# A change to a kernel

A Trainium2 kernel in raw Bass. Each change is traced through the code before it is run; then its result is given, and at the end why.

## The inputs

From the reference program:

~~~python
D_MODEL = 1024
BATCH = 1
SEQ = 512
DEPTH = 1
GRID_W = 64
CTX_LEN = 256
N_MIXERS = 4
EPS = 1e-6
N_MOD = 6
FNET_GROUPS = 4
FNET_GROUP_DIM = D_MODEL // FNET_GROUPS
NA_HEADS = 16
NA_HEAD_DIM = D_MODEL // NA_HEADS
NA_WIN_ROWS = 8
NA_WIN_COLS = 16
SG_CHUNK = 128
SG_GROUPS = 4
SG_DIM = D_MODEL
SG_GROUP_DIM = SG_DIM // SG_GROUPS
ATT_HEADS = 16
ATT_KV_HEADS = 4
ATT_GROUP = ATT_HEADS // ATT_KV_HEADS
ATT_HEAD_DIM = D_MODEL // ATT_HEADS
ATT_Q_BLOCK = 128
ROPE_THETA = 10000.0
FFN_DIM = 2816
FFN_CONV = 3
MIX_WIDTH = D_MODEL
RWKV_WIDTH = MIX_WIDTH // 2
POOL_WIDTH = MIX_WIDTH - RWKV_WIDTH
HEAD_SIZE = 64
N_HEADS = RWKV_WIDTH // HEAD_SIZE
D_DECAY_LORA = max(32, int(round(1.8 * RWKV_WIDTH ** 0.5 / 32)) * 32)
D_AAA_LORA = max(32, int(round(1.8 * RWKV_WIDTH ** 0.5 / 32)) * 32)
D_GATE_LORA = max(32, int(round(0.6 * RWKV_WIDTH ** 0.8 / 32)) * 32)
POOL_WINDOWS = (2, 4, 8, 16)
N_POOL_GROUPS = len(POOL_WINDOWS)
RWKV_COLS = sum(SPLIT_SIZES[:6])
def setup_inputs(seed=0):
    out = dict(first_inputs(seed))
    for name, value in second_inputs(seed + 1).items():
        if name != "x":
            out[name + "_2"] = value
    return out
def setup_inputs(seed=0):
    import zlib
    import numpy as np
    out = dict(_drawn_inputs(seed))
    spreads = {}
    factors = {'b_mod': 4.217,
     'g_norm_mix': 8.0,
     'g_norm_ffn': 7.515,
     'b_ffn_conv': 38.191,
     'w_lora_up_2': 7.835,
     'a0_2': 4.908,
     'ln_b_2': 8.0,
     'k_k_2': 3.08}
    for name, (base, spread) in spreads.items():
        noise = np.random.default_rng([zlib.crc32(name.encode()), seed]).standard_normal(out[name].shape)
        drawn = base * np.exp(spread * noise) if base else spread * noise
        out[name] = jnp.asarray(drawn.astype(out[name].dtype))
    for name, factor in factors.items():
        out[name] = (out[name] * factor).astype(out[name].dtype)
    return out
~~~

## The kernel

This version passes the check below. Parts that the changes do not touch are left out, as marked.

~~~python
from contextlib import ExitStack
import numpy as np
import concourse.bass as bass
from concourse import mybir
P = 128
T = 512
D = 1024
KT = D // P
F = 2816
FT = F // P
TT_ = T // P
FG = 256
NCOS = T // 2 + 2
NSIN = T // 2
NF = NCOS + NSIN
RW = 512
HS = 64
PAIRS = RW // P
CH = 64
NCH = T // CH
NCP = NCH // 2
EPS = 1e-6
GN_EPS = 64e-5
L2_EPS = 1e-12
KAPPA = float(np.exp(-0.5))
# ... lines 26 to 32 stand in the diff
U_UP0 = U_FNET + KT
U_DN0 = U_UP0 + 2 * FT
U_UP1 = U_DN0 + FT
U_DN1 = U_UP1 + 2 * FT
U_IN = U_DN1 + FT
U_OUT = U_IN + len(IN_STARTS)
U_UP2 = U_OUT + KT
U_DN2 = U_UP2 + 2 * FT
# ... lines 41 to 44 left out
Y_ORDER = sorted([("y_out", m + 1, m) for m in range(KT - Y_POOL)] + [("y_out_pool", m + 1, KT - Y_POOL + m) for m in range(Y_POOL)],
                 key=lambda y: y[1] * (9 if y[0] == "y_out_pool" else 5))
# ... lines 47 to 55 left out
NCONST = 3 * P + len(WINDOWS) * PADW
NMASK = 4 * P + len(LEVELS) * P + P
INVERT = range(2, len(LEVELS) + 1)
LAST = len(LEVELS)
# ... lines 60 to 65 stand in the diff
        if i < 2 * KT:
            n = i % 7
        elif i < 5 * KT:
# ... lines 69 to 75 left out
        last[n] = i
# ... lines 77 to 79 left out
        self.bank, self.MB, self.MK, self.TT, self.T = bank, MB, MK, TT, T
        self.U, self.X, self.AA, self.BT, self.KT, self.VT = U, X, AA, BT, KT, VT
        self.MT, self.GH, self.S, self.RP, self.y, self.ysq, self.OV, self.sd = MT, GH, S, RP, y, ysq, OV, sd
# ... lines 83 to 111 left out
def build(nc, a_vec, a_const, a_mask, a_x, a_xt, a_cs, a_wmod, a_w, a_lora, a_pool, out):
# ... lines 113 to 115 left out
    MUL, ADD, SUB, MAX = ALU.mult, ALU.add, ALU.subtract, ALU.max
    with ExitStack() as ctx:
# ... lines 118 to 123 left out
        def view(name, shape, offset, dt=f32):
            return nc.alloc_sbuf_tensor_at(name, shape, dt, offset=offset)
        def fresh(name, shape, dt=f32):
            return view(name, shape, reserve(int(np.prod(shape[1:]))), dt)
# ... lines 128 to 137 left out
        hid_hi = view("hid_hi", [P, FT * T], o_hid, f32r)
        hid_lo = view("hid_lo", [P, FT * T], o_hid + 4 * FT * T, f32r)
        o_misc = reserve(3 * D)
        o_acc = reserve(D)
        o_sums = reserve(2 * T)
        sumsq = view("sumsq", [P, T], o_sums)
        o_rstd = o_sums + 4 * T
        rstd = view("rstd", [P, T], o_rstd)
# ... lines 146 to 148 left out
        small = fresh("small", [P, 64])
        assert place[0] <= nc.sbuf_usable_end, (place[0], nc.sbuf_usable_end)
        ident, ones, bones = const[:, 0:P], const[:, P:2 * P], const[:, 2 * P:3 * P]
        inv_count = const[:, 3 * P:]
        c_silu, gain, sh_dc = small[:, 0:8], small[:, 8:16], small[:, 16:24]
        x_ss, gain2, one_minus_ka, g_both = small[:, 24:28], small[:, 28:36], small[:, 36:40], small[:, 40:48]
        y_dc, g_mid2 = small[:, 48:56], small[:, 56:64]
        def v(name, i=0, n=1):
            return vec[:, VEC[name] + i:VEC[name] + i + n]
# ... lines 158 to 169 left out
        mid_sq = view("mid_sq", [P, T], o_hid + 4 * KT * T)
# ... lines 171 to 183 left out
        o_tb = o_misc + 4 * 4 * T
        def tiles(name, first, n=1):
            return view(name, [P, n, T], o_hid + 4 * T * first)
        rAR = view("rAR", [P, 2, PAIRS, T], o_hid)
        rA, rR = rAR[:, 0, :, :], rAR[:, 1, :, :]
# ... lines 189 to 204 stand in the diff
            def w(name, shape):
                return view(f"{name}{n}", shape, places[name])
# ... lines 207 to 223 left out
        ps = ctx.enter_context(nc.psum_tensor("ps", [P, 8, T], f32))
        sems = {}
        def sem(name):
            if name not in sems:
                sems[name] = ctx.enter_context(nc.semaphore(name))
            return sems[name]
# ... lines 230 to 239 left out
        unit_used = sem("unit_used")
# ... lines 241 to 243 left out
        def step_waits(eng, p):
            def on(sems_, steps):
# ... lines 246 to 252 stand in the diff
        @block.sync
        def _(sp):
            sp.dma_start(vec[:, :], a_vec).then_inc(sem("loaded_vec"), 16)
            for t in range(TT_):
                sp.dma_start(x_tok[:, t, :], a_x[t * P:(t + 1) * P, :]).then_inc(sem(f"loaded_x{t}"), 16)
            sp.dma_start(cs_raw[:, :, :], a_cs).then_inc(sem("loaded_cs"), 16)
            sp.dma_start(const[:, :], a_const).then_inc(sem("loaded_const"), 16)
            def load_unit(u):
                if u >= RING:
                    sp.wait_ge(lo_done, u - RING + 1)
                sp.dma_start(raw[:, u % RING, :], a_w[u]).then_inc(raw_full[u % RING], 16)
# ... lines 264 to 302 left out
            sp.wait_ge(sem("chan_mm"), KT)
# ... lines 304 to 311 left out
            sp.wait_ge(sem("mod_mm"), 6)
            sp.dma_start(lora[:, :, :], a_lora[:, 0:2, :]).then_inc(sem("loaded_lora"), 16)
            sp.dma_start(g_lora[:, :], a_lora[:, 2, :]).then_inc(sem("loaded_lora"), 16)
# ... lines 315 to 321 stand in the diff
            for ready, n, m in Y_ORDER:
                sp.wait_ge(sem(ready), n)
                sp.dma_start(out[m * P:(m + 1) * P, :], act_out[:, m, :]).then_inc(sem("stored"), 16)
            sp.wait_ge(sem("stored"), 16 * KT)
        @block.gpsimd
        def _(pool):
            def low(u, slot):
                pool.wait_ge(hi_done, u + 1)
                nc.gpsimd.tensor_tensor(w_lo[:, slot, :], raw[:, slot, :], w_hi[:, slot, :].bitcast(f32), SUB).then_inc(lo_done, 1)
# ... lines 331 to 344 left out
            def sum_squares(stage):
                s = ffn_sems(stage)
                for m in range(1, KT):
                    pool.wait_ge(s["nx_sq"], m + 1)
                    if m > 1:
                        pool.wait_ge(s["nx_sum"], m - 1)
                    nc.gpsimd.tensor_tensor(sumsq[:, :], sq_buf[:, 0, :] if m == 1 else sumsq[:, :], sq_buf[:, m, :], ADD).then_inc(s["nx_sum"], 1)
# ... lines 352 to 355 left out
            low_through(U_IN + AHEAD - 1, U_OUT)
            u_next = U_OUT
            def pooling(g, win):
                def step(ins):
                    n_chain[0] += 1
# ... lines 361 to 367 stand in the diff
                while k < win:
                    dst = pool_b if src is not pool_b else pool_c
                    step(nc.gpsimd.tensor_tensor(dst[:, PADW:], src[:, PADW:], src[:, PADW - k:PADW + T - k], ADD))
                    src, k = dst, 2 * k
                inv = inv_count[:, g * PADW:(g + 1) * PADW]
                step(nc.gpsimd.tensor_tensor(src[:, PADW:2 * PADW], src[:, PADW:2 * PADW], inv, MUL))
                step(nc.gpsimd.tensor_tensor(src[:, 2 * PADW:], src[:, 2 * PADW:], inv[:, PADW - 1:PADW].to_broadcast([P, T - PADW]), MUL))
# ... lines 375 to 381 stand in the diff
                pool.wait_ge(sem("pool_chain"), n_chain[0])
            for g in range(len(WINDOWS) - 1):
                pooling(g, WINDOWS[g])
            n_step = [0, 0]
            def pair(p):
# ... lines 387 to 394 left out
                def joining(n):
# ... lines 396 to 399 left out
                    for c in range(NCP):
                        ins = nc.gpsimd.tensor_tensor(b.X[:, c, :, :], b.MB[:, c, 0:2, :], mask_lv[:, n - 1:n, :].to_broadcast([P, 2, P]), MUL)
# ... lines 402 to 428 left out
            pool.wait_ge(ffn_sems(2)["rstd"], 1)
# ... lines 430 to 432 left out
        def _(act):
            def after(s, n):
                act.wait_ge(s, n)
# ... lines 436 to 444 left out
            def chain(ins):
                n_chain[0] += 1
                ins.then_inc(a_chain, 1)
                act.wait_ge(a_chain, n_chain[0])
# ... lines 449 to 453 left out
            nc.scalar.activation(x_ss, x_ss, ACT.Sqrt, bias=v("eps"), scale=1.0 / D).then_inc(sem("x_sd"), 1)
# ... lines 455 to 477 left out
            def squares(s_new, s_sq, m, dst, ready=None):
# ... lines 479 to 481 left out
                nc.scalar.activation(dst, xT[:, m, :], ACT.Square).then_inc(s_sq, 1)
            def x0_square(m):
                squares(sem("x0_new"), sem("x0_sq"), m, sumsq[:, :] if m == 0 else sq_buf[:, m, :])
            for m in range(KT):
                high_n(U_FNET + m + AHEAD)
                if m >= SQ_LAG:
# ... lines 488 to 497 stand in the diff
                    after(sem("a_lo"), m - 1)
                nc.scalar.activation(a_buf[:, m % 2, :], t_buf[:, m % 2, :], ACT.Identity, bias=mod(SH2, m), scale=gain2[:, m:m + 1]).then_inc(sem("a_new"), 1)
                after(sem("a_new"), m + 1)
                nc.scalar.activation(act_hi[:, m, :], a_buf[:, m % 2, :], ACT.Copy).then_inc(sem("a_hi"), 1)
            def ffn(stage, u_up, u_dn):
                s = ffn_sems(stage)
                def up_pair(i, first):
                    for q in range(2):
                        j = 2 * i + q
                        for h in range(2):
                            off = u_up + 2 * q + h + AHEAD
                            high(4 * i + off, off % RING, i + off // RING)
                        if stage == 0:
                            act.wait_ge(unit_used, u_up + 2 * j + 1)
                            if not first:
                                act.wait_ge(s["hid_lo"], j - 1)
                            nc.scalar.activation(g_buf[:, q, :], ps[:, 2 * q, :], ACT.Identity, bias=b_conv(j), scale=tap(1, j)).then_inc(s["c1"], 1)
                        act.wait_ge(s["act_in"], j + 1)
                        nc.scalar.activation(g_buf[:, q, :], g_buf[:, q, :], ACT.Silu).then_inc(s["silu"], 1)
                        act.wait_ge(s["hid"], j + 1)
                        nc.scalar.activation(hid_hi[:, bass.ds(j * T, T)], g_buf[:, q, :], ACT.Copy).then_inc(s["hid_hi"], 1)
                up_pair(0, True)
                with act.Fori(1, FT // 2) as i:
                    up_pair(i, False)
                for kt in range(FT - 1):
                    high_n(u_dn + kt + AHEAD)
# ... lines 524 to 527 left out
            def next_input(s, m, g):
                after(s["x_new"], m + 1)
                nc.scalar.activation(act_hi[:, m, :], xT[:, m, :], ACT.Copy, scale=v(g, m)).then_inc(s["nx_hi"], 1)
                if m == KT - 1:
                    high_n(U_IN + AHEAD - 1)
                nc.scalar.activation(sq_buf[:, m, :], xT[:, m, :], ACT.Square).then_inc(s["nx_sq"], 1)
            after(sem("wm_used"), 5 * KT)
            ffn(0, U_UP0, U_DN0)
            s0 = ffn_sems(0)
            after(sem("g_both"), 1)
            for m in range(KT):
                after(s0["x_new"], m + 1)
                nc.scalar.activation(act_hi[:, m, :], xT[:, m, :], ACT.Copy, scale=g_both[:, m:m + 1]).then_inc(s0["nx_hi"], 1)
# ... lines 541 to 581 stand in the diff
                b = sets[p % 2]
                def did(name, ins):
# ... lines 584 to 651 left out
            act.wait_ge(vector_step[1], at(VE_STEPS, PAIRS - 1, "out"))
            mix_hi(PAIRS - 1)
            for m in range(KT):
                if m:
                    high_n(U_OUT + m + AHEAD)
# ... lines 657 to 663 stand in the diff
                nc.scalar.activation(act_out[:, m, :], xT[:, m, :], ACT.Copy, scale=v("g_last", m)).then_inc(sem("y_gained"), 1)
            for m in range(KT):
                squares(s2["x_new"], s2["nx_sq"], m, sumsq[:, :] if m == 0 else sq_buf[:, m, :])
# ... lines 667 to 673 stand in the diff
            count = {}
            def chain(ins, name=None):
                s = v_chain if name is None else sem(name)
                count[name] = count.get(name, 0) + 1
                ins.then_inc(s, 1)
                ve.wait_ge(s, count[name])
            def tt(o, a, b, op, name=None):
                chain(nc.vector.tensor_tensor(o, a, b, op), name)
            def stt(o, a, s, b, op0, op1, name=None):
                chain(nc.vector.scalar_tensor_tensor(o, a, s, b, op0, op1), name)
            def tsc(o, a, s1, s2, op0, op1, name=None):
                chain(nc.vector.tensor_scalar(o, a, s1, s2, op0, op1), name)
# ... lines 686 to 743 left out
            def x0_sum(m):
                after(sem("x0_sq"), m + 1)
                tt(sumsq[:, :], sumsq[:, :], sq_buf[:, m, :], ADD, "x0_sum")
            for m in range(KT):
# ... lines 748 to 755 left out
                if m > SQ_LAG:
                    x0_sum(m - SQ_LAG)
                if m == KT - 1:
                    x0_sum(KT - SQ_LAG)
                after(unit_used, U_FNET + m + 1)
# ... lines 761 to 770 stand in the diff
            for m in range(KT):
                if m >= 2:
                    after(sem("a_new"), m - 1)
                tt(t_buf[:, m % 2, :], xT[:, m, :], rstd[:, :], MUL, "t_new")
# ... lines 775 to 777 left out
            def ffn(stage, u_up):
                s = ffn_sems(stage)
                def tap(k, j):
                    return vec[:, bass.ds(VEC["conv"] + k * FT + j, 1)]
                def up_pair(i, first):
                    for q in range(2):
                        j = 2 * i + q
                        gate, val, g, u_ = ps[:, 2 * q, :], ps[:, 2 * q + 1, :], g_buf[:, q, :], u_buf[:, q, :]
                        if stage == 0:
                            ve.wait_ge(s["c1"], j + 1)
                            nc.vector.scalar_tensor_tensor(g[:, 1:T], gate[:, 0:T - 1], tap(0, j), g[:, 1:T], MUL, ADD).then_inc(s["c2"], 1)
                            ve.wait_ge(s["c2"], j + 1)
                            nc.vector.scalar_tensor_tensor(g[:, 0:T - 1], gate[:, 1:T], tap(2, j), g[:, 0:T - 1], MUL, ADD).then_inc(s["act_in"], 1)
                            ve.wait_ge(s["silu"], j + 1)
                            ve.wait_ge(unit_used, u_up + 2 * j + 2)
                            nc.vector.tensor_tensor(g, val, g, MUL).then_inc(s["hid"], 1)
                        else:
                            ve.wait_ge(unit_used, u_up + 2 * j + 1)
                            if not first:
                                ve.wait_ge(s["hid_lo"], j - 1)
                            nc.vector.tensor_tensor(g, gate, rstd[:, :], MUL).then_inc(s["act_in"], 1)
                            ve.wait_ge(unit_used, u_up + 2 * j + 2)
                            nc.vector.tensor_tensor(u_, val, rstd[:, :], MUL).then_inc(s["val_read"], 1)
                            ve.wait_ge(s["silu"], j + 1)
                            ve.wait_ge(s["val_read"], j + 1)
                            nc.vector.tensor_tensor(g, g, u_, MUL).then_inc(s["hid"], 1)
                        ve.wait_ge(s["hid_hi"], j + 1)
                        nc.vector.tensor_tensor(hid_lo[:, bass.ds(j * T, T)], g, hid_hi[:, bass.ds(j * T, T)].bitcast(f32), SUB).then_inc(s["hid_lo"], 1)
                up_pair(0, True)
                if stage == 0:
                    for i in range(1, 4):
                        for k in range(3 * i - 3, min(3 * i, KT)):
                            wm(GT2 * KT + k)
# ... lines 811 to 817 stand in the diff
                with ve.Fori(4 if stage == 0 else 1, FT // 2) as i:
                    up_pair(i, False)
                ve.wait_ge(s["hid_lo"], FT)
            def next_x(stage, scale, g):
                s, f = ffn_sems(stage), f"f{stage}_"
# ... lines 823 to 829 left out
                for m in range(KT):
                    after(s["down_tile"], m + 1)
                    stt(xT[:, m, :], ps[:, m, :], mod(GT2, m) if scale is None else scale, xT[:, m, :], MUL, ADD, f + "x_new")
                    if gains is not None and m:
                        low(m - 1)
                    if gains is None and m > 1:
# ... lines 836 to 842 stand in the diff
                if stage == 0:
                    after(s["nx_sq"], 1)
                    tsc(mid_sq[:, :], sq_buf[:, 0, :], g_mid2[:, 0:1], None, MUL, ALU.bypass)
# ... lines 846 to 859 stand in the diff
            next_x(0, None, None)
            ffn(1, U_UP1)
            next_x(1, 0.5, "g_in")
            chain(nc.vector.memset(pads[:, :, 0:1], 0.0))
# ... lines 864 to 911 stand in the diff
            n_step = [0, 0]
            def pair(p):
                pe_did, ve_did, ac_did, po_did = step_waits(ve, p)
# ... lines 915 to 965 left out
                for half, k, odd in (("a", 3, 0), ("b", 2, 1)):
                    pe_did(f"N{half}")
                    for c in range(odd, NCH, 2):
                        ins = nc.vector.scalar_tensor_tensor(b.S[:, c, :], bank(k)[:, (c // 2) * P:(c // 2 + 1) * P], pchunk[:, p, c:c + 1], mask_bd, MUL, MUL)
# ... lines 970 to 1001 left out
            def closing():
# ... lines 1003 to 1012 left out
                ve.wait_ge(tensor_step[1], at(PE_STEPS, PAIRS - 1, "Nb"))
# ... lines 1014 to 1016 left out
            for m in range(KT):
                after(unit_used, U_OUT + m + 1)
                tt(xT[:, m, :], ps[:, m % 4, :], xT[:, m, :], ADD, "x2_new")
                if m:
                    after(sem("x2_sq"), m + 1)
                    tt(sumsq[:, :], sumsq[:, :], sq_buf[:, m, :], ADD, "x2_sum")
# ... lines 1023 to 1029 stand in the diff
            for m in range(KT - Y_POOL):
                tt(act_out[:, m, :], act_out[:, m, :], rstd[:, :], MUL, "y_out")
        @block.tensor
        def _(pe):
# ... lines 1034 to 1076 left out
            pe.sem_inc(unit_used, 1)
            def unit_by_output(u, slot, bank, ready=None):
# ... lines 1079 to 1083 left out
                last.then_inc(unit_used, 1)
            MOD_TILES = {1: GT1, 3: SH2, KT - 2: SC2}
            for m in range(KT):
                if m == KT - 1:
                    after(sem("x0_new"), 1)
# ... lines 1089 to 1098 stand in the diff
                    for q in range(2):
                        j = 2 * i + q
                        for h in range(2):
                            off = u_up + 2 * q + h
                            if not first:
                                if stage == 0:
                                    pe.wait_ge(s["act_in"] if h == 0 else s["hid"], j - 1)
                                else:
                                    pe.wait_ge(s["act_in"] if h == 0 else s["val_read"], j - 1)
# ... lines 1108 to 1136 left out
                for m in range(KT):
                    for kt in (FT - 2, FT - 1):
                        x = slice(kt * T, (kt + 1) * T)
                        last = three(ps[:, m, :], *blk((u_dn + kt) % RING, m), hid_hi[:, x], hid_lo[:, x], False, kt == FT - 1)
                    last.then_inc(s["down_tile"], 1)
                after(s["down_tile"], KT)
                pe.sem_inc(unit_used, 2)
            ffn(0, U_UP0, U_DN0, sem("a_lo"), lambda: mod_columns(GT2))
# ... lines 1145 to 1177 stand in the diff
                if i >= 4:
# ... lines 1179 to 1185 stand in the diff
            def pair(p):
                _, ve_did, ac_did, po_did = step_waits(pe, p)
                b = sets[p % 2]
# ... lines 1189 to 1194 left out
                for k, (name, src) in enumerate((("tA", rA), ("tB", rB), ("tK", rK), ("tV", rV))):
# ... lines 1196 to 1198 left out
                    for c in range(NCP):
                        cols = slice(c * P, (c + 1) * P)
# ... lines 1201 to 1203 left out
                for k, src in (("L", rB), ("K", rK)):
                    for i in range(NCP):
# ... lines 1206 to 1213 left out
                        for c in (c0, c0 + 1):
                            cols = slice(c * P, (c + 1) * P)
# ... lines 1216 to 1336 left out
            for m in range(KT):
                if m >= RING:
                    for k in others:
# ... lines 1340 to 1348 stand in the diff
    return w.reshape(KT, P, -1, P).transpose(2, 1, 0, 3).reshape(-1, P, D)
def _tables():
    l = np.arange(T)
    cos_k, sin_k = np.arange(NCOS), np.arange(NSIN)
    cs = np.concatenate([np.cos(2 * np.pi * (np.outer(l, cos_k) % T) / T), np.sin(2 * np.pi * (np.outer(l, sin_k) % T) / T)], 1)
    cs[:, NCOS] = 0.0
    cs = cs.reshape(TT_, P, NF).transpose(1, 0, 2)
# ... lines 1356 to 1368 left out
def kernel(**inputs):
# ... lines 1370 to 1372 left out
    cs, chan, const, mask = _tables()
    w_in = g["w_in_2"][0]
    mu = np.zeros(1600 + P, np.float32)
    mu[:g["mu_shift_2"].shape[1]] = g["mu_shift_2"][0]
    eps = np.full((P, 1), EPS, np.float32)
# ... lines 1378 to 1392 left out
    lora = np.zeros((P, 3, RW), np.float32)
# ... lines 1394 to 1409 left out
~~~

## The check

Each version is built for the chip and then run in the instruction-level simulator with its race detector on. The run must end, and the outputs must be finite and agree with the reference within bounds. A version can fail by a data race, a semaphore race, a deadlock, NaN or inf, wrong values, a read of memory that it has not written, or a refusal by the build. The simulator fills memory that was never written with NaN and refuses most reads of bytes that still belong to an earlier tile. The race detector takes semaphore waits and drains, with what follows from them, as order. Queue order serves between TensorE's matmuls and transposes, except in the row-tile case below; on another engine it does not order a compute instruction's write after an earlier compute instruction's read, whatever the distance. It also counts as data races, when nothing orders them, two engines on one PSUM bank and 32-partition quadrant, reads included; two matmuls from different row tiles of one tiling mode into one bank and quadrant; and two Pool instructions in which different Q7 cores both read or both write the same 16 partitions, the cores being counted from each operand's start partition. A wait on an engine's compute instruction covers its earlier compute instructions. Most reads of SBUF or PSUM bytes last written under another tensor's name are refused, padding included.

## Change 1, to the kernel above

~~~diff
--- before.py
+++ after.py
@@ -26,7 +26,11 @@
 WINDOWS = (2, 4, 8, 16)
 PADW = 16
 LEVELS = (1, 2, 4, 8, 16, 32)
-IN_STARTS_RW = [1536, 1600] + [s + P * p for p in range(PAIRS) for s in (512, 0, 1024)]
+IN_ORDER = [("wa", 0), ("gx", 0), ("k", 0), ("k", 1), ("r", 0), ("v", 0), ("k", 2), ("r", 1), ("v", 1), ("k", 3), ("r", 2), ("v", 2), ("r", 3), ("v", 3)]
+IN_FIRST = {"wa": 1536, "gx": 1600, "k": 512, "r": 0, "v": 1024}
+IN_AT = {unit: i for i, unit in enumerate(IN_ORDER)}
+NRW = len(IN_ORDER)
+IN_STARTS_RW = [IN_FIRST[name] + P * p for name, p in IN_ORDER]
 IN_STARTS = IN_STARTS_RW + [1696 + P * g for g in range(len(WINDOWS))]
 U_DFT = 0
 U_FNET = 1
@@ -60,6 +64,9 @@
 def fnet_bank(m):
     return (m + 6) % 7
 WM_MID = 11
+STATS = ("x0", "f0", "mid", "f1", "x2", "f2")
+def turn_of(which):
+    return STATS.index(which) + 1
 def wm_places():
     last, turns, res = {}, {}, []
     for i in range(6 * KT):
@@ -189,16 +196,18 @@
         rB, rK = tiles("rB", 8, 4), tiles("rK", 12, 4)
         rV, rBonus, rG = tiles("rV", 16, 4), tiles("rBonus", 20, 4), tiles("rG", 24, 4)
         pooled = tiles("pooled", 28, 4)
-        pk, sg, ag, cs, iv, nr, sq = (tiles(n, 32 + i) for i, n in enumerate(("pk", "sg", "ag", "cs", "iv", "nr", "sqk")))
+        pk, sq = tiles("pk", 32, 2), tiles("sqk", 34, 2)
+        kkt, rt, rkt = (tiles(n, 36 + i) for i, n in enumerate(("kkt", "rt", "rkt")))
         wa, gx, scan_mask = tiles("wa", 39), tiles("gx", 40), tiles("scan_mask", 41)
         pads = view("pads", [P, 2, T + 4], o_misc + 4 * T)
-        diff = view("diff", [P, T], o_misc)
         lora = view("lora", [P, 2, RW], o_acc)
         g_lora = view("g_lora", [P, RW], o_tb)
         w_pool = view("w_pool", [P, len(WINDOWS), P], o_tb + 4 * T)
         pool_b = view("pool_b", [P, PADW + T], o_hid + 4 * T * 42)
         pool_c = view("pool_c", [P, PADW + T], o_misc)
         pchunk = fresh("pchunk", [P, PAIRS, NCH])
+        norms = fresh("norms", [P, PAIRS, 2 * TT_])
+        one_minus_mu = small[:, 0:NRW]
         assert place[0] <= nc.sbuf_usable_end, (place[0], nc.sbuf_usable_end)
         act_out = view("act_out", [P, KT, T], o_act)
         def half_set(n, **places):
@@ -246,7 +255,7 @@
                 return lambda name: eng.wait_ge(sems_[p % 2], at(steps, p, name))
             return on(tensor_step, PE_STEPS), on(vector_step, VE_STEPS), on(scalar_step, AC_STEPS), on(pool_step, PO_STEPS)
         def ffn_sems(s):
-            names = ["act_in", "silu", "hid", "hid_hi", "hid_lo", "down_tile", "x_new", "nx_sq", "nx_sum", "stat", "sd"]
+            names = ["act_in", "silu", "hid", "hid_hi", "hid_lo", "down_tile", "x_new", "nx_sq", "nx_sum"]
             names += ["c1", "c2"] if s == 0 else ["val_read"]
             names += ["nx_hi", "nx_lo"] if s < 2 else ["rstd"]
             return {n: sem(f"f{s}_{n}") for n in names}
@@ -315,7 +324,7 @@
             sp.dma_start(w_pool[:, :, :], a_pool).then_inc(sem("loaded_lora"), 16)
             load_through(U_UP0 + 20, U_OUT + 2)
             sp.wait_ge(sem("za_read"), PAIRS)
-            sp.wait_ge(ffn_sems(1)["stat"], 1)
+            sp.wait_ge(sem("stat"), turn_of("f1"))
             sp.dma_start(mask4[:, :], a_mask[:, 0:4 * P]).then_inc(sem("loaded_masks"), 16)
             sp.dma_start(mask_lv[:, :, :], a_mask[:, 4 * P:].rearrange("p (l t) -> p l t", t=P)).then_inc(sem("loaded_masks"), 16)
             load_through(U_OUT + 2, NU)
@@ -361,7 +370,7 @@
                     ins.then_inc(sem("pool_chain"), 1)
                     pool.wait_ge(sem("pool_chain"), n_chain[0])
                 x = pooled[:, g, :]
-                pool.wait_ge(sem("in_read"), 2 + 3 * PAIRS + g + 1)
+                pool.wait_ge(sem("in_read"), NRW + g + 1)
                 step(nc.gpsimd.tensor_tensor(pool_b[:, PADW:PADW + 1], x[:, 0:1], ones[:, 0:1], MUL))
                 step(nc.gpsimd.tensor_tensor(pool_b[:, PADW + 1:], x[:, 1:T], x[:, 0:T - 1], ADD))
                 src, k = pool_b, 2
@@ -375,7 +384,7 @@
                 nc.gpsimd.tensor_tensor(x, src[:, PADW:], x, SUB).then_inc(sem("pooled"), 1)
                 pool.wait_ge(sem("pooled"), g + 1)
             n_chain = [0]
-            pool.wait_ge(sem("in_read"), 2 + 3 * PAIRS)
+            pool.wait_ge(sem("in_read"), NRW)
             for b_ in (pool_b, pool_c):
                 n_chain[0] += 1
                 nc.gpsimd.memset(b_[:, 0:PADW], 0.0).then_inc(sem("pool_chain"), 1)
@@ -488,10 +497,10 @@
                     x0_square(m - SQ_LAG)
             for m in range(KT - SQ_LAG, KT):
                 x0_square(m)
-            def root(s_stat, s_sd):
-                after(s_stat, 1)
-                nc.scalar.activation(rstd[:, :], ps[:, 6, :], ACT.Sqrt, bias=v("eps"), scale=1.0 / D).then_inc(s_sd, 1)
-            root(sem("x0_stat"), sem("x0_sd"))
+            def root(which):
+                after(sem("stat"), turn_of(which))
+                nc.scalar.activation(rstd[:, :], ps[:, 6, :], ACT.Sqrt, bias=v("eps"), scale=1.0 / D).then_inc(sem("sd"), 1)
+            root("x0")
             for m in range(KT):
                 after(sem("t_new"), m + 1)
                 if m >= 2:
@@ -541,41 +550,104 @@
                 if m == KT - 1:
                     high_n(U_UP1 + AHEAD - 1)
                 nc.scalar.activation(sq_buf[:, m, :], xT[:, m, :], ACT.Square).then_inc(s0["nx_sq"], 1)
-            after(s0["stat"], 1)
-            nc.scalar.activation(sumsq[:, :], ps[:, 6, :], ACT.Sqrt, bias=v("eps"), scale=1.0 / D).then_inc(s0["sd"], 1)
+            after(sem("stat"), turn_of("f0"))
+            nc.scalar.activation(sumsq[:, :], ps[:, 6, :], ACT.Sqrt, bias=v("eps"), scale=1.0 / D).then_inc(sem("sd"), 1)
             after(sem("mid_ms"), 1)
-            nc.scalar.activation(rstd[:, :], rstd[:, :], ACT.Sqrt).then_inc(sem("mid_sd"), 1)
+            nc.scalar.activation(rstd[:, :], rstd[:, :], ACT.Sqrt).then_inc(sem("sd"), 1)
             ffn(1, U_UP1, U_DN1)
             s1 = ffn_sems(1)
             for m in range(KT):
                 next_input(s1, m, "g_in")
-            root(s1["stat"], s1["sd"])
+            root("f1")
+            def own_share(i, dst):
+                after(sem("in_read"), i + 1)
+                name, p = IN_ORDER[i]
+                if name == "k" and p >= 2:
+                    after(sem("pk_used"), p - 1)
+                if name == "r" and p:
+                    after(sem("r_used"), p)
+                nc.scalar.activation(dst, pads[:, i % 2, 1:T + 1], ACT.Copy, scale=one_minus_mu[:, i:i + 1]).then_inc(sem("in_part"), 1)
+            def in_new(name, p=0):
+                after(sem("in_new"), IN_AT[name, p] + 1)
+            def decay_gates(p):
+                b = 4 + 2 * (p % 2)
+                after(sem("za_mm"), p + 1)
+                nc.scalar.activation(rA[:, p, :], ps[:, b, :], ACT.Sigmoid, bias=v("w0", p))
+                nc.scalar.activation(rB[:, p, :], ps[:, b + 1, :], ACT.Sigmoid, bias=v("a0", p)).then_inc(sem("za_read"), 1)
+            def key_gain(p):
+                after(sem("za_read"), p + 1)
+                nc.scalar.activation(rBonus[:, p, :], rB[:, p, :], ACT.Identity, bias=one_minus_ka[:, p:p + 1], scale=v("k_a", p)).then_inc(sem("key_gain"), 1)
+            def exponentials(p):
+                after(sem("cs_ready"), p + 1)
+                nc.scalar.activation(rK[:, p, :], rR[:, p, :], ACT.Exp, scale=KAPPA)
+                nc.scalar.activation(rA[:, p, :], rA[:, p, :], ACT.Exp, scale=-KAPPA).then_inc(sem("exps"), 1)
+                nc.scalar.activation(rR[:, p, :], rR[:, p, :], ACT.Exp, scale=-KAPPA).then_inc(sem("exps"), 1)
+            def key_square(p):
+                in_new("k", p)
+                if p >= 2:
+                    after(sem("bc_mm"), p - 1)
+                nc.scalar.activation(sq[:, p % 2, :], pk[:, p % 2, :], ACT.Square, scale=v("k_k", p)).then_inc(sem("sq_ready"), 1)
+            def key_norm(p):
+                b = (4, 5, 4, 4)[p]
+                after(sem("ss_mm"), p + 1)
+                nc.scalar.activation(norms[:, p, :], ps[:, b, 0:2 * TT_], ACT.Sqrt).then_inc(sem("nr_ready"), 1)
+            def widen(p):
+                after(sem("nr_inv"), p + 1)
+                nc.scalar.activation(sq[:, p % 2, :].rearrange("q (s k) -> q s k", k=HS), norms[:, p, :].unsqueeze(2).to_broadcast([P, 2 * TT_, HS]), ACT.Copy).then_inc(sem("nr_wide"), 1)
+            def gate_out(p):
+                after(sem("g_mm"), p + 1)
+                nc.scalar.activation(rG[:, p, :], ps[:, 4 + p, :], ACT.Copy).then_inc(sem("g_read"), 1)
             for i in range(len(IN_STARTS)):
                 if U_IN + i + AHEAD < U_OUT:
                     high_n(U_IN + i + AHEAD)
+                if i >= NRW:
+                    continue
+                name, p = IN_ORDER[i]
+                if i == 5:
+                    gate_out(0)
+                    gate_out(1)
+                if i == 6:
+                    gate_out(2)
+                    gate_out(3)
+                    key_norm(0)
+                    key_norm(1)
+                    widen(0)
+                    widen(1)
+                if i == 7:
+                    key_square(2)
+                if i == 8:
+                    key_norm(2)
+                if i == 10:
+                    key_square(3)
+                if i == 11:
+                    key_norm(3)
+                own_share(i, {"wa": wa[:, 0, :], "gx": gx[:, 0, :], "k": pk[:, p % 2, :], "r": rt[:, 0, :], "v": rV[:, p, :]}[name])
                 if i == 0:
-                    after(sem("in_read"), 1)
+                    in_new("wa")
                     nc.scalar.activation(wa[0:32, 0, :], wa[0:32, 0, :], ACT.Tanh).then_inc(sem("wa_ready"), 1)
                 if i == 1:
-                    after(sem("in_read"), 2)
+                    in_new("gx")
                     nc.scalar.activation(gx[:, 0, :], gx[:, 0, :], ACT.Sigmoid).then_inc(sem("g_in"), 1)
-                if 2 <= i < 2 + 3 * PAIRS and (i - 2) % 3 == 2:
-                    p = (i - 2) // 3
-                    after(sem("za_mm"), p + 1)
-                    if p:
-                        after(sem("prep"), p)
-                    chain(nc.scalar.activation(sg[:, 0, :], ps[:, 4, :], ACT.Sigmoid, bias=v("w0", p)))
-                    nc.scalar.activation(ag[:, 0, :], ps[:, 5, :], ACT.Sigmoid, bias=v("a0", p)).then_inc(sem("za_read"), 1)
-                    after(sem("in_read"), 3 + 3 * p)
-                    nc.scalar.activation(sq[:, 0, :], pk[:, 0, :], ACT.Square, scale=v("k_k", p)).then_inc(sem("sq_ready"), 1)
-                    after(sem("ss_mm"), p + 1)
-                    nc.scalar.activation(nr[:, 0, :], ps[:, 6, :], ACT.Sqrt).then_inc(sem("nr_ready"), 1)
-                    after(sem("cs_ready"), p + 1)
-                    chain(nc.scalar.activation(iv[:, 0, :], cs[:, 0, :], ACT.Exp, scale=KAPPA))
-                    chain(nc.scalar.activation(sg[:, 0, :], sg[:, 0, :], ACT.Exp, scale=-KAPPA))
-                    nc.scalar.activation(cs[:, 0, :], cs[:, 0, :], ACT.Exp, scale=-KAPPA).then_inc(sem("exps"), 1)
-                    after(sem("g_mm"), p + 1)
-                    nc.scalar.activation(rG[:, p, :], ps[:, 7, :], ACT.Copy).then_inc(sem("g_read"), 1)
+                if i == 2:
+                    key_square(0)
+                    decay_gates(0)
+                    decay_gates(1)
+                if i == 3:
+                    key_square(1)
+                    decay_gates(2)
+                    decay_gates(3)
+                    for q in range(PAIRS):
+                        key_gain(q)
+                if i == 4:
+                    exponentials(0)
+                    exponentials(1)
+                if i == 5:
+                    exponentials(2)
+                    exponentials(3)
+                if i == 8:
+                    widen(2)
+                if i == 11:
+                    widen(3)
             n_step = [0, 0]
             def pair(p):
                 pe_did, ve_did, ac_did, po_did = step_waits(act, p)
@@ -657,7 +729,7 @@
                 squares(sem("x2_new"), sem("x2_sq"), m, sumsq[:, :] if m == 0 else sq_buf[:, m, :])
             for m in range(KT):
                 nc.scalar.activation(act_hi[:, m, :], xT[:, m, :], ACT.Copy, scale=v("g_ffn2", m)).then_inc(sem("x2_hi"), 1)
-            root(sem("x2_stat"), sem("x2_sd"))
+            root("x2")
             ffn(2, U_UP2, U_DN2)
             s2 = ffn_sems(2)
             def gained(m):
@@ -667,7 +739,7 @@
                 if m:
                     gained(m - 1)
             gained(KT - 1)
-            root(s2["stat"], s2["sd"])
+            root("f2")
         @block.vector
         def _(ve):
             after = ve.wait_ge
@@ -761,10 +833,10 @@
                 stt(xT[:, m, :], ps[:, fnet_bank(m), :], mod(GT1, m), xT[:, m, :], MUL, ADD, "x0_new")
             for m in range(KT - SQ_LAG + 1, KT):
                 x0_sum(m)
-            def inverse(s_sd, name=None):
-                after(s_sd, 1)
+            def inverse(which, name=None):
+                after(sem("sd"), turn_of(which))
                 chain(nc.vector.reciprocal(rstd[:, :], rstd[:, :]), name)
-            inverse(sem("x0_sd"))
+            inverse("x0")
             def a_low(m):
                 after(sem("a_hi"), m + 1)
                 tt(act_lo[:, m, :], a_buf[:, m % 2, :], act_hi[:, m, :].bitcast(f32), SUB, "a_lo")
@@ -811,7 +883,7 @@
                         up_pair(i, False)
                     mod_out(GT2)
                 if stage == 1:
-                    ve.wait_ge(ffn_sems(0)["sd"], 1)
+                    ve.wait_ge(sem("sd"), turn_of("f0"))
                     chain(nc.vector.reciprocal(sumsq[:, :], sumsq[:, :]))
                     for m in range(KT):
                         stt(xT[:, m, :], xT[:, m, :], v("g_mid", m), sumsq[:, :], MUL, MUL)
@@ -836,7 +908,7 @@
                         add_square(m - 1)
                 if gains is None:
                     add_square(KT - 1)
-                    inverse(s["sd"], f + "rstd")
+                    inverse("f2", f + "rstd")
                     return
                 if gains is not None:
                     low(KT - 1)
@@ -846,14 +918,14 @@
                     for m in range(1, KT):
                         after(s["nx_sq"], m + 1)
                         stt(mid_sq[:, :], sq_buf[:, m, :], g_mid2[:, m:m + 1], mid_sq[:, :], MUL, ADD, "mid_sum")
-                    after(s["sd"], 1)
+                    after(sem("sd"), turn_of("f0"))
                     tsc(rstd[:, :], ps[:, 6, :], EPS / D, EPS * EPS, MUL, ADD)
-                    after(sem("mid_stat"), 1)
+                    after(sem("stat"), turn_of("mid"))
                     stt(rstd[:, :], ps[:, 7, :], 1.0 / D, rstd[:, :], MUL, ADD, "mid_ms")
-                    after(sem("mid_sd"), 1)
+                    after(sem("sd"), turn_of("mid"))
                     chain(nc.vector.reciprocal(rstd[:, :], rstd[:, :]))
                     return
-                inverse(s["sd"])
+                inverse("f1")
             ffn(0, U_UP0)
             tt(g_mid2, v("g_mid", 0, KT), v("g_mid", 0, KT), MUL)
             tt(g_both, v("g_mid", 0, KT), v("g_ffn1", 0, KT), MUL, "g_both")
@@ -864,48 +936,89 @@
             chain(nc.vector.memset(scan_mask[:, 0, :], 1.0))
             chain(nc.vector.memset(scan_mask[:, 0, 0:T:CH], 0.0))
             tsc(one_minus_ka, v("k_a", 0, PAIRS), -1.0, 1.0, MUL, ADD)
+            tsc(one_minus_mu, v("mu", 0, NRW), -1.0, 1.0, MUL, ADD)
+            def normed(i):
+                after(unit_used, U_IN + i + 1)
+                tt(pads[:, i % 2, 1:T + 1], ps[:, i % 4, :], rstd[:, :], MUL, "in_read")
             def shifted(i, dst):
-                after(unit_used, U_IN + i + 1)
-                pad = pads[:, i % 2, :]
-                tt(pad[:, 1:T + 1], ps[:, i % 4, :], rstd[:, :], MUL)
-                tt(diff[:, :], pad[:, 0:T], pad[:, 1:T + 1], SUB)
-                stt(dst, diff[:, :], v("mu", i), pad[:, 1:T + 1], MUL, ADD, "in_read")
+                after(sem("in_part"), i + 1)
+                stt(dst, pads[:, i % 2, 0:T], v("mu", i), dst, MUL, ADD, "in_new")
+            def decay(p):
+                after(sem("za_read"), p + 1)
+                chain(nc.vector.tensor_tensor_scan(rR[:, p, :], scan_mask[:, 0, :], rA[:, p, :], 0.0, MUL, ADD))
+                tt(rA[:, p, :], rR[:, p, :], rA[:, p, :], SUB, "cs_ready")
+            def key(p):
+                after(sem("key_gain"), p + 1)
+                tt(rBonus[:, p, :], rBonus[:, p, :], pk[:, p % 2, :], MUL)
+            def key_norm(p):
+                after(sem("nr_ready"), p + 1)
+                tsc(norms[:, p, :], norms[:, p, :], L2_EPS, None, MAX, ALU.bypass)
+                chain(nc.vector.reciprocal(norms[:, p, :], norms[:, p, :]), "nr_inv")
+            def removal(p):
+                after(sem("bc_mm"), p + 1)
+                after(sem("exps"), 2 * p + 2)
+                stt(kkt[:, 0, :], pk[:, p % 2, :], v("k_k", p), ps[:, (6, 7, 4, 5)[p], :], MUL, MUL, "pk_used")
+                stt(rA[:, p, :], kkt[:, 0, :], -1.0, rA[:, p, :], MUL, MUL)
+                tt(kkt[:, 0, :], kkt[:, 0, :], rB[:, p, :], MUL)
+                tt(rB[:, p, :], kkt[:, 0, :], rK[:, p, :], MUL)
+                tt(rK[:, p, :], rBonus[:, p, :], rK[:, p, :], MUL)
+            def receptance(p):
+                if p:
+                    after(sem("bonus_mm"), p)
+                stt(rkt[:, 0, :], rt[:, 0, :], v("r_k", p), rBonus[:, p, :], MUL, MUL, "rk_ready")
+                after(sem("exps"), 2 * p + 2)
+                chain(nc.vector.tensor_copy(pchunk[:, p, :], rR[:, p, CH - 1:T:CH]))
+                tt(rR[:, p, :], rt[:, 0, :], rR[:, p, :], MUL, "r_used")
+            def bonus(p):
+                after(sem("bonus_mm"), p + 1)
+                tt(rBonus[:, p, :], ps[:, (5, 5, 4, 5)[p], :], rV[:, p, :], MUL, "prep")
             def pool_input(g):
-                i = 2 + 3 * PAIRS + g
+                i = NRW + g
                 after(unit_used, U_IN + i + 1)
                 tt(pooled[:, g, :], ps[:, i % 4, :], rstd[:, :], MUL, "in_read")
-            shifted(0, wa[:, 0, :])
-            shifted(1, gx[:, 0, :])
-            for p in range(PAIRS):
-                i = 2 + 3 * p
-                shifted(i, pk[:, 0, :])
-                shifted(i + 1, rR[:, p, :])
-                shifted(i + 2, rV[:, p, :])
-                after(sem("za_read"), p + 1)
-                chain(nc.vector.tensor_tensor_scan(cs[:, 0, :], scan_mask[:, 0, :], sg[:, 0, :], 0.0, MUL, ADD))
-                tt(sg[:, 0, :], cs[:, 0, :], sg[:, 0, :], SUB, "cs_ready")
-                after(sem("nr_ready"), p + 1)
-                tsc(nr[:, 0, :], nr[:, 0, :], L2_EPS, None, MAX, ALU.bypass)
-                chain(nc.vector.reciprocal(nr[:, 0, :], nr[:, 0, :]))
-                stt(nr[:, 0, :], pk[:, 0, :], v("k_k", p), nr[:, 0, :], MUL, MUL)
-                after(sem("exps"), p + 1)
-                stt(rA[:, p, :], nr[:, 0, :], -1.0, sg[:, 0, :], MUL, MUL)
-                tt(sq[:, 0, :], nr[:, 0, :], ag[:, 0, :], MUL)
-                tt(rB[:, p, :], sq[:, 0, :], iv[:, 0, :], MUL)
-                tsc(ag[:, 0, :], ag[:, 0, :], v("k_a", p), one_minus_ka[:, p:p + 1], MUL, ADD)
-                tt(ag[:, 0, :], ag[:, 0, :], pk[:, 0, :], MUL)
-                tt(rK[:, p, :], ag[:, 0, :], iv[:, 0, :], MUL)
-                if p == PAIRS - 1:
-                    pool_input(0)
-                stt(pk[:, 0, :], rR[:, p, :], v("r_k", p), ag[:, 0, :], MUL, MUL, "rk_ready")
-                chain(nc.vector.tensor_copy(pchunk[:, p, :], cs[:, 0, CH - 1:T:CH]))
-                tt(rR[:, p, :], rR[:, p, :], cs[:, 0, :], MUL)
-                if p == PAIRS - 1:
-                    pool_input(1)
-                after(sem("bonus_mm"), p + 1)
-                tt(rBonus[:, p, :], ps[:, 6, :], rV[:, p, :], MUL, "prep")
-            pool_input(2)
-            pool_input(3)
+            for i, (name, p) in enumerate(IN_ORDER):
+                if i == 6:
+                    removal(0)
+                normed(i)
+                if i == 7:
+                    key(1)
+                    removal(1)
+                if i == 9:
+                    removal(2)
+                if i == 12:
+                    removal(3)
+                shifted(i, {"wa": wa[:, 0, :], "gx": gx[:, 0, :], "k": pk[:, p % 2, :], "r": rt[:, 0, :], "v": rV[:, p, :]}[name])
+                if i == 3:
+                    decay(0)
+                    decay(1)
+                if i == 4:
+                    decay(2)
+                    decay(3)
+                    key(0)
+                if i == 5:
+                    receptance(0)
+                    key_norm(0)
+                    key_norm(1)
+                if i == 7:
+                    receptance(1)
+                    bonus(0)
+                if i == 8:
+                    key_norm(2)
+                    key(2)
+                if i == 9:
+                    bonus(1)
+                if i == 10:
+                    receptance(2)
+                if i == 11:
+                    key_norm(3)
+                    key(3)
+                if i == 12:
+                    receptance(3)
+                    bonus(2)
+                if i == 13:
+                    bonus(3)
+            for g in range(len(WINDOWS)):
+                pool_input(g)
             after(unit_used, U_OUT)
             ve.sem_inc(sem("in_done"), 1)
             after(sem("loaded_masks"), 32)
@@ -1023,7 +1136,7 @@
             for m in range(KT):
                 after(sem("x2_hi"), m + 1)
                 stt(act_lo[:, m, :], xT[:, m, :], v("g_ffn2", m), act_hi[:, m, :].bitcast(f32), MUL, SUB, "x2_lo")
-            inverse(sem("x2_sd"))
+            inverse("x2")
             ffn(2, U_UP2)
             next_x(2, 0.5, None)
             after(sem("y_gained"), KT)
@@ -1089,10 +1202,10 @@
                 unit_by_output(U_FNET + m, (U_FNET + m) % RING, fnet_bank(m), sem("f_lo") if m == 0 else None)
                 if m in MOD_TILES:
                     mod_columns(MOD_TILES[m])
-            def stat(s_sum, n, s_stat, bank=6, sums=sumsq[:, :]):
+            def stat(s_sum, n, bank=6, sums=sumsq[:, :]):
                 after(s_sum, n)
-                nc.tensor.matmul(ps[:, bank, :], ones, sums, start=True, stop=True).then_inc(s_stat, 1)
-            stat(sem("x0_sum"), KT - 1, sem("x0_stat"))
+                nc.tensor.matmul(ps[:, bank, :], ones, sums, start=True, stop=True).then_inc(sem("stat"), 1)
+            stat(sem("x0_sum"), KT - 1)
             def ffn(stage, u_up, u_dn, ready, mid):
                 s = ffn_sems(stage)
                 def up_pair(i, first):
@@ -1145,33 +1258,75 @@
             s0, s1, s2 = (ffn_sems(i) for i in range(3))
             def mid_stats():
                 after(s0["x_new"], KT)
-                stat(s0["nx_sum"], KT - 1, s0["stat"])
-                stat(sem("mid_sum"), KT - 1, sem("mid_stat"), 7, mid_sq[:, :])
+                stat(s0["nx_sum"], KT - 1)
+                stat(sem("mid_sum"), KT - 1, 7, mid_sq[:, :])
             ffn(1, U_UP1, U_DN1, s0["nx_lo"], mid_stats)
+            def decay_product(p):
+                b = 4 + 2 * (p % 2)
+                cols = slice(p * P, (p + 1) * P)
+                after(sem("wa_ready"), 1)
+                after(sem("loaded_lora"), 48)
+                if p >= 2:
+                    after(sem("za_read"), p - 1)
+                nc.tensor.matmul(ps[:, b, :], lora[:, 0, cols], wa[:, 0, :], start=True, stop=True)
+                nc.tensor.matmul(ps[:, b + 1, :], lora[:, 1, cols], wa[:, 0, :], start=True, stop=True).then_inc(sem("za_mm"), 1)
+            def gate_product(p):
+                after(sem("g_in"), 1)
+                after(sem("za_read"), PAIRS - 1 + p // 2)
+                nc.tensor.matmul(ps[:, 4 + p, :], g_lora[:, p * P:(p + 1) * P], gx[:, 0, :], start=True, stop=True).then_inc(sem("g_mm"), 1)
+            def key_sums(p):
+                b = (4, 5, 4, 4)[p]
+                after(sem("sq_ready"), p + 1)
+                if p < 2:
+                    after(sem("g_read"), p + 1)
+                else:
+                    after(sem("pk_used"), (1, 3)[p - 2])
+                for t in range(TT_):
+                    last = nc.tensor.matmul(ps[:, b, 2 * t:2 * t + 2], sq[:, p % 2, t * P:(t + 1) * P], bones[:, 0:P:HS], start=True, stop=True)
+                last.then_inc(sem("ss_mm"), 1)
+            def key_scale(p):
+                after(sem("nr_wide"), p + 1)
+                if p < 2:
+                    after(sem("g_read"), p + 3)
+                for t in range(TT_):
+                    last = nc.tensor.matmul(ps[:, (6, 7, 4, 5)[p], t * P:(t + 1) * P], sq[:, p % 2, t * P:(t + 1) * P], ident, start=True, stop=True)
+                last.then_inc(sem("bc_mm"), 1)
+            def bonus_product(p):
+                after(sem("rk_ready"), p + 1)
+                if p == 1:
+                    after(sem("prep"), 1)
+                nc.tensor.matmul(ps[:, (5, 5, 4, 5)[p], :], bones, rkt[:, 0, :], start=True, stop=True).then_inc(sem("bonus_mm"), 1)
             def small_products(i):
-                if 2 <= i < 2 + 3 * PAIRS and (i - 2) % 3 == 1:
-                    p = (i - 2) // 3
-                    cols = slice(p * P, (p + 1) * P)
-                    after(sem("wa_ready"), 1)
-                    after(sem("loaded_lora"), 48)
-                    if p:
-                        after(sem("za_read"), p)
-                    nc.tensor.matmul(ps[:, 4, :], lora[:, 0, cols], wa[:, 0, :], start=True, stop=True)
-                    nc.tensor.matmul(ps[:, 5, :], lora[:, 1, cols], wa[:, 0, :], start=True, stop=True).then_inc(sem("za_mm"), 1)
-                    after(sem("g_in"), 1)
-                    if p:
-                        after(sem("g_read"), p)
-                    nc.tensor.matmul(ps[:, 7, :], g_lora[:, cols], gx[:, 0, :], start=True, stop=True).then_inc(sem("g_mm"), 1)
-                if 2 <= i < 2 + 3 * PAIRS and (i - 2) % 3 == 2:
-                    p = (i - 2) // 3
-                    after(sem("sq_ready"), p + 1)
-                    if p:
-                        after(sem("prep"), p)
-                    nc.tensor.matmul(ps[:, 6, :], bones, sq[:, 0, :], start=True, stop=True).then_inc(sem("ss_mm"), 1)
-                if 5 <= i < 5 + 3 * PAIRS and (i - 5) % 3 == 1:
-                    p = (i - 5) // 3
-                    after(sem("rk_ready"), p + 1)
-                    nc.tensor.matmul(ps[:, 6, :], bones, pk[:, 0, :], start=True, stop=True).then_inc(sem("bonus_mm"), 1)
+                if i == 2:
+                    decay_product(0)
+                    decay_product(1)
+                if i == 3:
+                    decay_product(2)
+                    decay_product(3)
+                if i == 4:
+                    gate_product(0)
+                    gate_product(1)
+                if i == 5:
+                    gate_product(2)
+                    gate_product(3)
+                    key_sums(0)
+                    key_sums(1)
+                if i == 6:
+                    key_scale(0)
+                    key_scale(1)
+                    bonus_product(0)
+                if i == 7:
+                    key_sums(2)
+                if i == 8:
+                    bonus_product(1)
+                    key_scale(2)
+                if i == 10:
+                    key_sums(3)
+                if i == 11:
+                    key_scale(3)
+                    bonus_product(2)
+                if i == 13:
+                    bonus_product(3)
             for i in range(len(IN_STARTS)):
                 if i == 0:
                     after(s1["x_new"], KT)
@@ -1179,7 +1334,7 @@
                     after(sem("in_read"), i - 3)
                 unit_by_output(U_IN + i, (U_IN + i) % RING, i % 4, s1["nx_lo"] if i == 0 else None)
                 if i == 0:
-                    stat(s1["nx_sum"], KT - 1, s1["stat"])
+                    stat(s1["nx_sum"], KT - 1)
                 small_products(i)
             after(sem("in_done"), 1)
             n_step = [0, 0]
@@ -1340,9 +1495,9 @@
                         out_block(m, k, k == 0, False)
                 out_block(m, PAIRS - 1, False, True)
             after(sem("x2_new"), KT)
-            ffn(2, U_UP2, U_DN2, sem("x2_lo"), lambda: stat(sem("x2_sum"), KT - 1, sem("x2_stat")))
+            ffn(2, U_UP2, U_DN2, sem("x2_lo"), lambda: stat(sem("x2_sum"), KT - 1))
             after(s2["x_new"], KT)
-            stat(s2["nx_sum"], KT - 1, s2["stat"])
+            stat(s2["nx_sum"], KT - 1)
 def _columns(a):
     return np.asarray(a).reshape(-1, P).T
 def _by_output(w):
~~~

### Trace

1. The diff, in order.
- IN_ORDER, IN_FIRST, IN_AT and NRW=14 replace the start list. STATS and turn_of number the norms 1 to 6.
- In the hid region pk and sqk become two tiles each (32-35), and kkt, rt, rkt sit at 36-38. cs, iv, sg, ag, nr and diff go. norms [P,4,8] is fresh, and one_minus_mu is small[:,0:14].
- Per-stage stat/sd semaphores become the shared "stat" and "sd". SP now waits for stat 4.
- Pool waits change to in_read 14 and 14+g+1.
- ACT: root(which), own_share, decay_gates, key_gain, exponentials, key_square, key_norm, widen, gate_out.
- Vector: normed, shifted, decay, key, key_norm, removal, receptance, bonus.
- PE: stat, decay_product, gate_product, key_sums, key_scale, bonus_product, on banks 4-7.

2. Shared "stat": can a wait be met by the wrong increment? Every increment comes from the `stat` matmul on PE, in the order x0, f0, mid, f1, x2, f2. The values 1 to 6 match turn_of. "sd" is raised only by ACT, in the order x0, f0, mid, f1, x2, f2. The vector wait in stage 1 for turn_of("f0")=2 comes after an earlier wait for 3, so it passes. One producer with a monotone count closes this.

3. Input columns. IN_ORDER has 14 entries: wa, gx and four each of k, r, v, as many as 2+3*4. Starts are 1536, 1600, then 512, 640, 0, 1024 and so on. `v("mu", i)` is indexed by i, and its host packing is in left-out lines, so it cannot be judged beyond this.

4. small[:,0:14] covers the former c_silu and gain[:,0:6]. It is written after `next_x(1, ...)`, long after x0's gains (`scale=gain2`, another slice) and the modulation. ACT reads it in own_share after `in_read` i+1, which the vector raises after its chained tsc. The bytes stay under the name small.

5. Is pads slot i%2 overwritten too early? For i=2, normed(2) writes slot 0. shifted(0) has waited `in_part` 1, which is ACT's read of slot 0, and its own stt is chained. A middle trip, i=7: shifted(5) waited in_part 6. The last, i=13: shifted(11) waited 12. Column 0 comes from the chained memset.

6. Do the first units deadlock? i=0: normed(0), in_read 1, own_share(0), in_part 1, shifted(0), in_new 1, Tanh, wa_ready. i=2: PE runs decay_product(0) and (1) into banks 4/5 and 6/7, za_mm 2, and ACT reads them, za_read 2. Bank 6 held the f1 statistic, whose read by root precedes wa_ready on ACT. i=3: decay_product(2) waits za_read 1 and (3) waits 2, so ACT reaches za_read 4. gate_product(0) and (1) need 3, and (2) and (3) need 4. All are satisfiable.

7. Middle of the loop. PE at i=4 gives g_mm 2, and ACT at i=5 runs gate_out(0) and (1). PE at i=5 then runs key_sums with g_read 1 and 2. ACT at i=6 does gate_out(2) and (3), key_norm(0), and the vector's key_norm(0) after shifted(5) gives nr_inv 1. widen(0) follows, then PE key_scale(0) needs g_read 3, already there, so bc_mm 1 frees removal(0). No cycle appears up to here.

8. exponentials(p), reached by ACT at i=4 after own_share(4). The code is:
`after(sem("cs_ready"), p + 1)`
`nc.scalar.activation(rK[:, p, :], rR[:, p, :], ACT.Exp, scale=KAPPA)`
`nc.scalar.activation(rA..., rA..., ...).then_inc(sem("exps"), 1)`
`nc.scalar.activation(rR[:, p, :], rR[:, p, :], ACT.Exp, scale=-KAPPA).then_inc(sem("exps"), 1)`.
For p=0 the wait is cs_ready 1, which orders the vector's scan output in rR before the first read. What orders the first instruction's read of rR[:,0,:] before the third's write to the same 2048 bytes per partition?

9. The candidates are few. The first activation carries no increment. The second raises exps to 1, but ACT never waits for exps; only the vector does, at 2p+2=2, after the third. Nothing stands between the three except queue order. The removed block had `chain(...)` around both the iv and the sg activations, and chain makes ACT wait on a_chain. That wait ordered the read of cs before cs was overwritten in place. The new function has neither chain. The check says queue order on an engine other than TensorE does not order a write after an earlier read, whatever the distance. The pair is therefore unordered.

10. Does another wait help by accident? The cs_ready wait of exponentials(1) comes after the third instruction of p=0, so it is too late. p=1 repeats the pattern on rR[:,1,:], and at i=5 so do p=2 and 3. The middle instruction touches rA only. The race exists on every schedule.

11. Other same-engine neighbours on ACT. decay_gates writes rA then rB, disjoint, from separate banks; za_read on the second covers the first. key_gain waits za_read p+1 before it reads rB. widen(0) writes sq tile 0 after nr_inv 1, which follows nr_ready, which follows ss_mm 1, so PE's reads of sq are over. Tanh on wa waits in_new 1.

12. Vector reuse. removal(0) raises pk_used at its first stt, and own_share(6) for k2 waits pk_used 1 before it overwrites pk tile 0. key(0) has read pk by then, on the chained vector queue. rt is rewritten for r1 after r_used 1. rkt is rewritten in receptance(1) after bonus_mm 1. These hold.

13. Operand legality. Broadcasting norms through `unsqueeze(2)` is a free-dimension step of 0 on a ScalarE input. key_sums writes 8 fp32 columns of one bank, disjoint for each t. norms adds 128 bytes per partition; the total cannot be formed from the printed lines.

14. Weighing. The count of waits and the bank turns traced are satisfiable, and no wrong value follows from the algebra seen. The one certain fault is the unordered read and write of rR by the first and third activations of exponentials, met at i=4 for p=0. The forecast is a data race in SBUF on the ScalarE queue.

Verdict before the run: it fails with a data race (chance of passing: 5 in 100).

### Result

The version passed the check. It also gave the right result on a Trainium2 chip.

## Why change 1 passed

A near version failed with a data race:

~~~text
PsumBankConflict: PSUM bank conflict (core 0): PE WRITE(ps) and the earlier Activation READ(ps) both use PSUM bank 5, partitions 0-31, and nothing orders them: the earlier instruction is Activation instruction #413 and engine PE is only synchronized with Activation instructions through #402.
Prior Instruction I-1463 : ACT Activation wait:S[ss_mm]>=2 out=[dt.float32@norms_105_set+8:[[32, 128], [1, 8]]] in=[dt.float32@ps_set+2560:[[4096, 128], [1, 8]], 0, 1, 0] func=ActivationFunctionType.Sqrt  update:S[nr_ready]++1
[cut]
~~~

From that version to this one:

~~~diff
--- before.py
+++ after.py
@@ -982,6 +982,6 @@
                 normed(i)
                 if i == 7:
+                    key(1)
                     removal(1)
-                    key(1)
                 if i == 9:
                     removal(2)
@@ -1313,7 +1313,7 @@
                     key_sums(1)
                 if i == 6:
-                    bonus_product(0)
                     key_scale(0)
                     key_scale(1)
+                    bonus_product(0)
                 if i == 7:
                     key_sums(2)
~~~

The easiest place to break is PSUM bank 5. `key_sums(1)` writes it, ACT's `key_norm(1)` reads it with Sqrt, and `bonus_product(0)` overwrites it through `(5, 5, 4, 5)[p]`.

The bonus product's own wait, `after(sem("rk_ready"), p + 1)`, covers only `receptance(0)`. The vector issues that before its `key_norm(0)` and `key_norm(1)`, so it says nothing about ACT's read. In this version `key_scale(0)` and `key_scale(1)` stand in front. Their `after(sem("nr_wide"), p + 1)` waits for 1 and then 2, raised by `widen(0)` and `widen(1)`; both follow `key_norm(1)` on ACT, so the wait for 1 already covers the read. The check's rule decides: a wait on an engine's compute instruction covers its earlier compute instructions.

The near version ran `bonus_product(0)` before `key_scale(0)`. Its message names a PE write and the Activation read of bank 5 at `wait:S[ss_mm]>=2`, out to `norms` at +8, which is `key_norm(1)`. PE was synchronized only through #402, short of #413.

The other differing lines matter too. With `removal(1)` before `key(1)`, rK would take an rBonus not yet multiplied by pk, and `pk_used` would rise before key's read of pk. That failure is not run separately. `key(1)` first avoids both.

The trace in hindsight. Steps 10 and 14 forecast wrongly; step 8 only asks the question. They called the rR read and overwrite in `exponentials` a race, in step 10 "on every schedule". The pass shows only that the checker did not report it here, and the chip gave the right result. No semaphore wait does stand between the two activations, as step 9 says. The quoted queue-order rule would flag this pair, so rule and run disagree; the printed material does not settle why, and the Trainium skill calls the ScalarE queue strict FIFO but gives no measurement for this write after read.

No step visited the bank 5 turn from `key_norm(1)` to `bonus_product(0)`. Step 7 stopped at `key_scale(0)`, and step 12 checked only SBUF reuse. Listing the users of bank 5 in order would have shown both the hazard and the `nr_wide` waits that close it. Step 12 also closed pk with `key(0)` alone; the order of `key(1)` and `removal(1)` was not checked. Step 14's phrase "bank turns traced" overstates what was done.

To carry over. When small products share PSUM banks across engines, list each bank's readers and writers in issue order and find, for each overwrite, the wait that covers the last reader. That wait may belong to a neighbouring product, so the order of the calls is part of the protection.
